# A change to a kernel

A Trainium2 kernel in raw Bass. Each change is traced through the code before it is run; then its result is given, and at the end why.

## The inputs

From the reference program:

~~~python
D_MODEL = 1024
BATCH = 1
SEQ = 2048
DEPTH = 1
DEC_BATCH = 8
DEC_SEQ = 1
PAST_LEN = 16384
PAGE_SIZE = 128
ML_HEADS = 4
ML_DK = D_MODEL // 8
ML_DV = D_MODEL // 8
ML_WIDTH = ML_HEADS * ML_DV
ML_QK_WIDTH = ML_HEADS * ML_DK
ML_CHUNK = 128
CM_HEADS = 4
CM_HEAD_DIM = D_MODEL // 8
CM_WIDTH = CM_HEADS * CM_HEAD_DIM
CM_CHUNK = 128
MIX_WIDTH = ML_WIDTH + CM_WIDTH
IN_SIZES = (ML_QK_WIDTH, ML_QK_WIDTH, ML_WIDTH, ML_WIDTH, ML_HEADS, ML_HEADS, CM_WIDTH, CM_WIDTH)
N_IN = sum(IN_SIZES)
D_FF = -(-8 * D_MODEL // (3 * 256)) * 256
N_MOD = 6
EPS = 1e-6
kernel_name = "hybrid_mlstm_chunkmlp_decode_step"
_drawn_inputs = setup_inputs
def setup_inputs(seed: int = 0) -> dict:
    key = jax.random.key(seed)
    ks = jax.random.split(key, 24)
    f = jnp.float32
    nrm = lambda k_, s: jax.random.normal(k_, s, f)
    inp = {}
    inp['x_prompt'] = nrm(ks[0], (BATCH, SEQ, D_MODEL))
    inp['x_sample'] = nrm(ks[1], (DEC_BATCH, DEC_SEQ, D_MODEL))
    inp['c_prompt'] = nrm(ks[2], (BATCH, D_MODEL))
    inp['c_sample'] = nrm(ks[3], (DEC_BATCH, D_MODEL))
    inp['state_mlstm_C'] = 0.5 * nrm(ks[4], (DEPTH, DEC_BATCH, ML_HEADS, ML_DV, ML_DK))
    inp['state_mlstm_n'] = 0.5 * nrm(ks[5], (DEPTH, DEC_BATCH, ML_HEADS, ML_DK))
    inp['state_mlstm_m'] = nrm(ks[6], (DEPTH, DEC_BATCH, ML_HEADS))
    inp['w_ada'] = nrm(ks[7], (DEPTH, D_MODEL, N_MOD * D_MODEL)) * D_MODEL ** -0.5
    inp['b_ada'] = 0.02 * nrm(ks[8], (DEPTH, N_MOD * D_MODEL))
    inp['g_norm1'] = 1.0 + 0.05 * nrm(ks[9], (DEPTH, D_MODEL))
    inp['w_in'] = nrm(ks[10], (DEPTH, D_MODEL, N_IN)) * D_MODEL ** -0.5
    f_bias = jnp.broadcast_to(jnp.linspace(3.0, 6.0, ML_HEADS, dtype=f), (DEPTH, ML_HEADS))
    i_bias = 0.1 * nrm(ks[11], (DEPTH, ML_HEADS))
    inp['b_gate'] = jnp.concatenate([i_bias, f_bias + 0.05 * nrm(ks[12], (DEPTH, ML_HEADS))], axis=-1)
    inp['g_mlstm_head'] = 1.0 + 0.05 * nrm(ks[13], (DEPTH, ML_HEADS, ML_DV))
    inp['ln_v_g'] = 1.0 + 0.05 * nrm(ks[14], (DEPTH, CM_HEADS, CM_HEAD_DIM))
    inp['ln_v_b'] = 0.02 * nrm(ks[15], (DEPTH, CM_HEADS, CM_HEAD_DIM))
    inp['w_s'] = nrm(ks[16], (DEPTH, CM_HEADS, CM_CHUNK, CM_CHUNK)) * CM_CHUNK ** -0.5
    inp['b_s'] = 1.0 + 0.1 * nrm(ks[17], (DEPTH, CM_HEADS, CM_CHUNK))
    inp['w_out'] = nrm(ks[18], (DEPTH, MIX_WIDTH, D_MODEL)) * MIX_WIDTH ** -0.5
    inp['g_norm2'] = 1.0 + 0.05 * nrm(ks[19], (DEPTH, D_MODEL))
    inp['w_gate_up'] = nrm(ks[20], (DEPTH, D_MODEL, 2 * D_FF)) * D_MODEL ** -0.5
    inp['w_down'] = nrm(ks[21], (DEPTH, D_FF, D_MODEL)) * D_FF ** -0.5
    inp['g_final'] = 1.0 + 0.05 * nrm(ks[22], (D_MODEL,))
    return inp
def setup_inputs(seed=0):
    import zlib
    import numpy as np
    out = dict(_drawn_inputs(seed))
    spreads = {}
    factors = {'g_mlstm_head': 4.37, 'ln_v_b': 2.856}
    for name, (base, spread) in spreads.items():
        noise = np.random.default_rng([zlib.crc32(name.encode()), seed]).standard_normal(out[name].shape)
        drawn = base * np.exp(spread * noise) if base else spread * noise
        out[name] = __import__('jax').numpy.asarray(drawn.astype(out[name].dtype))
    for name, factor in factors.items():
        out[name] = (out[name] * factor).astype(out[name].dtype)
    return out
~~~

## The kernel

This version passes the check below. Parts that the changes do not touch are left out, as marked.

~~~python
from contextlib import ExitStack
import concourse.bass as bass
from concourse import mybir
F32 = mybir.dt.float32
F32R = mybir.dt.float32r
BF16 = mybir.dt.bfloat16
ALU = mybir.AluOpType
ACT = mybir.ActivationFunctionType
AX = mybir.AxisListType
P = 128
D = 1024
KT = D // P
SEQ = 2048
BLK = 512
NBLK = SEQ // BLK
TT = BLK // P
H = 4
HW = H * P
NB = 8
# ... lines 20 to 22 left out
FT = DFF // P
N_IN = 6 * HW + 2 * H
Q0, K0, V0, O0, GATE0 = 0, HW, 2 * HW, 3 * HW, 4 * HW
U0 = GATE0 + 2 * H
S0 = U0 + HW
EPS = 1e-6
QSCALE = float(P) ** -0.5
MASKED = -1.0e30
IN_COLS = [c0 + P * i for c0 in (V0, K0, Q0, S0, O0, U0) for i in range(H)]
N_WIN = len(IN_COLS)
# ... lines 33 to 37 left out
ND = len(DOWN_K)
NSLAB = S_DOWN + ND * KT
# ... lines 40 to 45 stand in the diff
    def __init__(self, sem, per=0, before=0):
        self.sem, self.per, self.before = sem, per, before
    def at(self, blk, n):
        return blk * self.per + (self.before + n)
def hybrid_step(nc, x_prompt, x_sample, c_prompt, c_sample, state_C, state_n, state_m, w_ada, b_ada,
# ... lines 51 to 54 left out
    with ctx:
        base = 16512
        def place(name, shape, dt, at):
            return nc.alloc_sbuf_tensor_at(name, shape, dt, offset=base + at)
# ... lines 59 to 68 left out
        act_hi, U = new("act_hi", [P, FT, BLK], F32R)
        act_lo, _ = new("act_lo", [P, FT, BLK], F32R)
        x_sb, X = new("x_sb", [P, TT, D], F32)
        x1, X1 = new("x1", [P, TT, D], F32)
        work, WK = new("work", [P, 4, BLK], F32)
        raw, _ = new("raw", [P, 2, KT, P], F32)
        w_hi, WH = new("w_hi", [P, 2, KT, P], F32R)
        w_lo, WL = new("w_lo", [P, 2, KT, P], F32R)
        kb = 1024
# ... lines 78 to 96 left out
        CT, _ = new("CT", [P, H, P], F32)
        NT, _ = new("NT", [P, H], F32)
        modS, _ = new("modS", [P, 4, KT, NB], F32)
        xsT, _ = new("xsT", [P, KT, NB], F32)
        s_mix, _ = new("s_mix", [P, 2 * H, 2, NB], F32R)
# ... lines 102 to 109 left out
        ident, _ = new("ident", [P, P], F32)
# ... lines 111 to 113 left out
        prmT, _ = new("prmT", [P, NPR], F32)
# ... lines 115 to 118 left out
        onerow, _ = new("onerow", [P, P], F32)
# ... lines 120 to 127 left out
        WD, _ = new("WD", [P, TT, H], F32)
        dd, _ = new("dd", [P, 4, H], F32)
        SS, _ = new("SS", [P, TT, H], F32)
# ... lines 131 to 133 left out
        MV, _ = new("MV", [P, TT, H, 2], F32)
# ... lines 135 to 153 left out
        s_y = beside("s_y", [D])
        assert s_off[0] <= TT * D * 4
        stage = place("stage", [P, 4, KT * 512], F32, U)
# ... lines 157 to 187 stand in the diff
        T = bank[2:4]
        SP_, EP_, N1, N2 = bank[4:8]
        VST_BANK = [T[0], T[1], N1, N2]
        ML_BANK = [T[0], T[1], SP_, EP_]
# ... lines 192 to 194 left out
        def sem(name):
            if name not in sems:
                sems[name] = ctx.enter_context(nc.semaphore(name))
            return sems[name]
        def signal(name, per, before=0):
# ... lines 200 to 261 left out
        def each_head(ap, n=P):
            return ap.unsqueeze(2).broadcast_to([ap.shape[0], ap.shape[1], n])
# ... lines 264 to 322 left out
        def _(pool):
# ... lines 324 to 345 left out
            def power(done, out, src, width, rows):
                pool.tensor_tensor(out, src, half[0:rows, 0:width], ALU.pow).then_inc(done, 1)
# ... lines 348 to 351 left out
            def root(blk, n):
                pool.wait_ge(ms.sem, ms.at(blk, n + 1))
                power(rs.sem, rrt[:, :], msq[:, :], TT, P)
            pool.wait_ge(sem("half_set"), 1)
# ... lines 356 to 366 stand in the diff
                        pool.wait_ge(col_done.sem, col_done.at(blk, 1))
                    else:
# ... lines 369 to 373 left out
                for src_done, src, root_done, roots, x, done in (
# ... lines 375 to 377 left out
                    power(root_done.sem, by_row(roots), by_row(src), TT * H, P)
                    pool.wait_ge(root_done.sem, root_done.at(blk, 1))
                    v = x[:, :, :, :].rearrange("p c h e -> p (c h) e")
                    pool.tensor_tensor(v, v, each_head(by_row(roots)), ALU.mult).then_inc(done.sem, 1)
# ... lines 382 to 384 left out
                if not last:
# ... lines 386 to 389 left out
                    pool.sem_inc(x_next.sem, 1)
# ... lines 391 to 398 left out
                if not last:
                    pool.sem_inc(x1_free.sem, 1)
            def sample_root(n):
# ... lines 402 to 407 stand in the diff
            pool.dma_start(m_prompt[0].rearrange("o h -> h o"), mst[0:H, 0:1]).then_inc(sem("fin_out"), 16)
            pool.wait_ge(sem("fin_set"), 1)
# ... lines 410 to 414 left out
        def _(act):
            def fetch(name, dst, src, single=False):
                act.dma_start(dst, src, allow_slow_non_contiguous=single).then_inc(sem(name), 16)
# ... lines 418 to 458 left out
            def sample_squares(done):
                act.activation(tmp[0:NB, :], xs[0:NB, :], ACT.Square, accum_out=sm["sums"][:, :])\
                    .then_inc(done, 1)
            act.wait_ge(sem("xs_in"), 16)
# ... lines 463 to 496 stand in the diff
                    act.wait_ge(slab_used.sem, slab_used.at(blk, s - 1) + j)
                act.activation(w_hi[:, s % 2], raw[:, s % 2], ACT.Copy).then_inc(hi_done.sem, 1)
            def norm_tile(blk, n, k, a_col, b_col):
                act.wait_ge(trx.sem, trx.at(blk, n * KT + k + 1))
                act.wait_ge(h_ready.sem, h_ready.at(blk, n * KT + k - 1))
                act.activation(work[:, 2 + k % 2], NT_BANK[k % 4][:, :], ACT.Identity,
                               scale=a_col[:, k:k + 1], bias=b_col[:, k:k + 1]).then_inc(h32.sem, 1)
            def mix_slab(blk, s):
                h = s % H
                dst, f, scale = [(vT, ACT.Copy, 1.0), (kT, ACT.Copy, 1.0), (qT, ACT.Copy, QSCALE),
# ... lines 507 to 509 left out
                act.activation(dst[:, h, :], G[s % 2][:, :], f, scale=scale).then_inc(evac.sem, 1)
            def gate_log(blk):
                act.wait_ge(row_n.sem, row_n.at(blk, 1))
                act.activation(rows[0:H, 3, :], rows[0:H, 2, :], ACT.Exp).then_inc(row_e.sem, 1)
                act.wait_ge(row_e.sem, row_e.at(blk, 1))
                act.activation(rows[0:H, 4, :], rows[0:H, 3, :], ACT.Ln, bias=1.0).then_inc(row_l.sem, 1)
            def gate_weights(blk):
                act.wait_ge(row_m.sem, row_m.at(blk, 1))
                for c in range(TT):
                    t = slice(c * P, (c + 1) * P)
                    act.activation(RT[32:32 + H, t], rows[0:H, 6, t], ACT.Exp, scale=-1.0,
                                   bias=mst[0:H, c:c + 1])
                    act.activation(RT[96:96 + H, t], RT[0:H, t], ACT.Exp,
                                   bias=R1[0:H, (c + 1) * P - 1:(c + 1) * P])
                act.activation(RT[64:64 + H, :], rows[0:H, 7, :], ACT.Exp, scale=-1.0)\
                    .then_inc(rt_ready.sem, 1)
            def chunk_a(blk, c):
# ... lines 527 to 529 left out
                act.activation(k_tm[:, :, :], T[0][:, :], ACT.Copy).then_inc(ktm_done.sem, 1)
                act.wait_ge(a_done.sem, a_done.at(blk, c + 1))
                if c > 0:
                    act.wait_ge(p_ready.sem, p_ready.at(blk, c))
                for h in range(H):
# ... lines 535 to 546 stand in the diff
                            .then_inc(gv_done.sem, 1)
                    elif step == "SO":
                        act.wait_ge(evac.sem, evac.at(blk, 5 * H))
                        act.activation(sigT[:, :, :], sigT[:, :, :], ACT.Sigmoid).then_inc(so_done.sem, 1)
# ... lines 551 to 554 left out
                    elif step[:-1] == "V":
                        c = int(step[1])
                        act.wait_ge(vtr.sem, vtr.at(blk, c + 1))
                        act.activation(v_tm[:, c], T[c % 2][:, :], ACT.Copy).then_inc(vtm_done.sem, 1)
# ... lines 559 to 613 left out
            def out_gate(blk, i, u, done, step, first, gates, g0):
                act.wait_ge(slab_used.sem, slab_used.at(blk, done) + i * step)
                act.wait_ge(ztr.sem, ztr.at(blk, first + u - 1) + i * 2)
                act.activation(work[:, u % 2], G[u % 2][:, :], ACT.Copy,
                               scale=gates[:, bass.ds(i * 2 + (g0 + u), 1)]).then_inc(evac.sem, 1)
            split_hi(0, 0, used=False)
# ... lines 620 to 627 stand in the diff
            fetch("ys_out", y_sample.rearrange("b s d -> (b s) d"), s_y[0:NB, :])
            act.wait_ge(sem("ys_out"), 16)
        @block.vector
        def _(ve):
# ... lines 632 to 634 left out
            def link(ins):
                at["n"] += 1
                ins.then_inc(chain.sem, 1)
                if at["blk"] is None:
                    ve.wait_ge(chain.sem, at["n"])
                else:
                    ve.wait_ge(chain.sem, chain.at(at["blk"], at["n"]))
            def round_off(n):
                while at["n"] < n:
                    k = min(n - at["n"], 100)
                    ve.sem_inc(chain.sem, k)
# ... lines 646 to 651 left out
            ve.memset(onerow[:, :], 1.0).then_inc(sem("ones"), 1)
# ... lines 653 to 657 left out
            ve.tensor_copy(sel8[:, :, :], each_head(ident[0:NB, 0:NB])).then_inc(sem("sel8_set"), 1)
# ... lines 659 to 703 left out
            def sample_norm(sums, mean, root, gain):
                ve.wait_ge(sem(sums), 1)
                ve.tensor_scalar(sm["mean2"][:, :], sm["sums"][:, :], 1.0 / D, EPS, ALU.mult, ALU.add)\
                    .then_inc(sem(mean), 1)
# ... lines 708 to 724 left out
            for j, (c, n) in enumerate(thin_in_cols):
                ve.wait_ge(thin_used.sem, thin_used.at(0, TH_IN + j + 1))
                link(ve.tensor_copy(proj[:, c:c + n], G[(TH_IN + j) % 2][0:NB, 0:n]))
                ve.sem_inc(thin_ev.sem, 1)
            q8, k8, v8 = (proj[:, c:c + HW] for c in (Q0, K0, V0))
            by_head = lambda a: a.rearrange("b (h e) -> b h e", h=H)
# ... lines 731 to 832 stand in the diff
                                 ALU.subtract).then_inc(lo_done.sem, 1)
            def split_vector(dst_hi, dst_lo, src):
                link(ve.tensor_copy(dst_hi, src))
                return ve.tensor_tensor(dst_lo, src, dst_hi.bitcast(F32), ALU.subtract)
# ... lines 837 to 851 left out
            def gate_scans(blk):
# ... lines 853 to 862 left out
                for c in range(TT):
                    t = slice(c * P, (c + 1) * P)
                    last = (c + 1) * P - 1
# ... lines 866 to 884 left out
            def chunk_b(blk, c):
                wi = col[:, c, 32:32 + H]
                em = col[:, c, 64:64 + H]
# ... lines 888 to 909 left out
            def vs_stats(blk):
# ... lines 911 to 920 left out
                mean = MV[:, :, :, 0].rearrange("p c h -> p (c h)")
# ... lines 922 to 1001 left out
            def sample_up():
                halves(SP_, FT, s_g[:, :, :])
                halves(EP_, FT, s_u[:, :, :])
                ve.sem_inc(sem("s_up"), 1)
# ... lines 1006 to 1017 stand in the diff
                        chunk_a(blk, int(step[1]))
                    elif step[0] == "B":
                        chunk_b(blk, int(step[1]))
                    elif step[:-1] == "CU":
# ... lines 1022 to 1030 left out
                with ve.Fori(0, FT) as i:
                    split_lo(blk, S_UP + 1, j=i * 2)
                    ve.wait_ge(evac.sem, evac.at(blk, N_WIN + N_OUT + 1) + i)
# ... lines 1034 to 1056 left out
                if last:
                    sample_scaled(2, s_x2[:, :, :])
                    ve.tensor_tensor(s_h32[:, :, :], s_t[:, :, :], each_head(prmT[:, PR_GF:PR_GF + KT], NB),
# ... lines 1060 to 1066 stand in the diff
            ve.tensor_copy(work[:, 0], T[0][:, :])
            ve.tensor_copy(work[0:H, 1, 0:P], T[1][0:H, 0:P]).then_inc(sem("fin_set"), 1)
# ... lines 1069 to 1073 left out
        def _(pe):
            mm = pe.matmul
            pe.sem_inc(thin_used.sem, 4)
# ... lines 1077 to 1089 left out
            pe.sem_inc(thin_ev.sem, 2)
# ... lines 1091 to 1095 left out
            pe.transpose(T[1][:, 0:NPR], prm[:, :], ident[0:NPR, 0:NPR]).then_inc(sem("prm_ps"), 1)
# ... lines 1097 to 1124 left out
            pe.wait_ge(sem("h1T_set"), 1)
            for j, (c, n) in enumerate(thin_in_cols):
# ... lines 1127 to 1159 stand in the diff
                for n, (k, r) in enumerate(tiles):
                    if before_tile is not None:
                        before_tile(k)
                    last = n == len(tiles) - 1
# ... lines 1164 to 1191 left out
            def gates(blk):
                pe.wait_ge(h32.sem, h32.at(blk, 0))
                for k in range(KT):
                    w = slice(36 * k, 36 * k + P)
                    pe.wait_ge(h_ready.sem, h_ready.at(blk, k + 1 - KT))
                    mm(EP_[:, :], gw_lo[:, w], hT_hi[:, k, :], start=k == 0, stop=False)
                    mm(EP_[:, :], gw_hi[:, w], hT_lo[:, k, :], start=False, stop=False)
# ... lines 1199 to 1204 stand in the diff
                ins.then_inc(col_ps.sem, 1)
            def decays(blk):
# ... lines 1207 to 1309 left out
            pe.sem_inc(zadd.sem, 2)
            pe.sem_inc(h_ready.sem, 2)
            pe.sem_inc(evac.sem, 1)
            pe.sem_inc(gated.sem, 1)
            pe.sem_inc(silu_done.sem, 1)
            pe.sem_inc(ct_done.sem, 1)
# ... lines 1316 to 1326 stand in the diff
                        v_tokens(blk, int(step[1]))
                    elif step[0] == "A":
                        chunk_a(blk, int(step[1]))
                    elif step[0] == "B":
# ... lines 1331 to 1350 left out
                with pe.Fori(0, FT // 2) as half_i:
                    for pair in range(2):
                        slabs, n = half_i * 4, half_i * 2
                        slab_ready(blk, S_UP + 2 * pair, slabs)
                        pe.wait_ge(evac.sem, evac.at(blk, N_WIN + N_OUT + pair) + n)
# ... lines 1356 to 1368 left out
                def down_gemm(n, u, i):
                    pe.wait_ge(evac.sem, evac.at(blk, N_WIN + N_OUT + FT + n - 1) + i * 2)
                    for q, (k0, k1) in enumerate(DOWN_K):
# ... lines 1372 to 1379 left out
                        if last:
                            if n == 0 and q == 0:
                                pe.wait_ge(sem("s_act_set"), 1)
                            ins = sample_product(s_columns(N2, n, i * 2), q % 2, s_act, tiles,
                                                 start=q == 0, stop=q == ND - 1)
                        ins.then_inc(slab_used.sem, 1)
                output(blk, KT, N_WIN + N_OUT + FT, down_gemm,
# ... lines 1387 to 1393 stand in the diff
            for h in range(H):
                pe.transpose(T[0][:, h * P:(h + 1) * P], CT[:, h, :], ident[:, :])
            pe.transpose(T[1][0:H, 0:P], NT[:, :], ident[:, :]).then_inc(sem("fin_ps"), 1)
# ... lines 1397 to 1423 left out
~~~

## The check

Each version is built for the chip and then run in the instruction-level simulator with its race detector on. The run must end, and the outputs must be finite and agree with the reference within bounds. A version can fail by a data race, a semaphore race, a deadlock, NaN or inf, wrong values, a read of memory that it has not written, or a refusal by the build. The simulator fills memory that was never written with NaN and refuses most reads of bytes that still belong to an earlier tile.

## Change 1, to the kernel above

~~~diff
--- before.py
+++ after.py
@@ -40,6 +40,8 @@
 PRE = [0, 1, 2, 3, "R1", 4, "V0", "R2", 5, "V1", "R3", 6, "V2", 7, "R4", "V3", 8, 9, "COL", 10, "WD", 11]
 MIX = ["A0", 12, "B0", 13, "A1", 14, "B1", 15, "GV", "A2", 16, "B2", 17, "VST", 18, "A3", 19, "SO", "B3",
        20, "CMS", "CU0", 21, "CU1", "ML", 22, "CU2", 23, "CU3"]
+FIRST = {0: ("SG",), 1: ("SW", "SB"), 2: ("SC",), 3: ("SV",), 4: ("SH", "C0"), 5: ("C1", "C2"), 6: ("C3",),
+         7: ("C4", "C5"), 8: ("C6",), 9: ("C7",), 10: ("SN",), 11: ("SX",)}
 PR_G1, PR_G2, PR_HEAD, PR_LNG, PR_GF = 0, 8, 16, 20, 24
 NPR = 32
 class Signal:
@@ -157,31 +159,31 @@
         proj = place("proj", [NB, N_IN], F32, U + 64 * kb)
         mod = place("mod", [R, NMOD * D], F32, HT)
         hTs = place("hTs", [P, KT, R], F32, HT + 24 * kb)
-        mixTs = place("mixTs", [P, 2 * H, NB], F32, WL + 7 * kb)
+        mixTs = place("mixTs", [P, 2 * H, NB], F32, X1 + 15 * kb + 768)
         prm = place("prm", [NPR, P], F32, HT + 27 * kb)
         C0 = place("C0", [P, NB, H, P], F32, U + 48 * kb)
         hrow = place("hrow", [NB, D], F32, X1)
-        g1b = place("g1b", [NB, D], F32, X1 + 4 * kb)
-        sel8 = place("sel8", [NB, NB, P], F32, X1 + 8 * kb)
-        lnrow = place("lnrow", [NB, 2, HW], F32, X1 + 12 * kb)
+        g1b = place("g1b", [NB, D], F32, WL)
+        sel8 = place("sel8", [NB, NB, P], F32, X1 + 4 * kb)
+        lnrow = place("lnrow", [NB, 2, HW], F32, U + 77 * kb)
         xs = place("xs", [R, D], F32, WK)
-        tmp = place("tmp", [P, D], F32, WK + 4 * kb)
+        tmp = place("tmp", [P, D], F32, U + 84 * kb)
         w_raw = place("w_raw", [P, H, P], F32, WH)
         gw_raw = place("gw_raw", [P, KT * 36 + 92], F32, WH + 2 * kb)
         lnb_lh = place("lnb_lh", [2, H, P], F32, WH + 4 * kb)
         cmb_rh = place("cmb_rh", [2, H, P], F32, WH + 6 * kb)
-        n0 = place("n0", [NB, H, P], F32, WL)
-        bcx = place("bcx", [NB, 4, H, NB], F32, WL + 2 * kb)
-        colq = place("colq", [P, 16, H, NB], F32, WL + 3 * kb)
+        n0 = place("n0", [NB, H, P], F32, X1 + 8 * kb)
+        bcx = place("bcx", [NB, 4, H, NB], F32, X1 + 14 * kb)
+        colq = place("colq", [P, 16, H, NB], F32, U + 81 * kb)
         sm = {}
-        sm_at = [WL + 5 * kb]
+        sm_at = [X1 + 14 * kb + 512]
         for n, w in (("g", 8), ("bg", 8), ("nA", 4), ("e", 4), ("l", 4), ("lf", 4), ("mi", 4), ("m", 4),
                      ("m0", 4), ("em", 4), ("qk", 4), ("nq", 4), ("den", 4), ("den2", 4), ("quant", 16),
                      ("sums", 1), ("mean2", 1), ("r", 1), ("w00", 4), ("bs0", 4), ("mean", 4), ("var", 4),
                      ("rv", 4)):
             sm[n] = place("sm_" + n, [NB, w], F32, sm_at[0])
             sm_at[0] += 32 if w <= 8 else 64
-        assert sm_at[0] <= WL + 7 * kb
+        assert sm_at[0] <= X1 + 15 * kb + 768
         assert base + top[0] <= 229344, top[0]
         bank = [ctx.enter_context(nc.psum_tensor(f"bank{i}", [P, 512], F32)) for i in range(8)]
         G = bank[0:2]
@@ -356,11 +358,6 @@
             root(0, -1)
             pool.wait_ge(sem("ms1s"), 1)
             power(sem("r1s"), sm["r"][:, :], sm["mean2"][:, :], 1, NB)
-            pool.wait_ge(sem("vars"), 1)
-            power(sem("rvs"), sm["rv"][:, :], sm["var"][:, :], H, NB)
-            pool.wait_ge(sem("msml"), 1)
-            power(sem("rmls"), colq[:, 9].rearrange("p h b -> p (h b)"),
-                  colq[:, 8].rearrange("p h b -> p (h b)"), H * NB, P)
             def pool_block(blk, last):
                 for c in range(TT):
                     if c == 0:
@@ -402,6 +399,11 @@
                 pool.wait_ge(sem("s_mean"), n)
                 power(sem("s_root"), s_r[:, :], s_ms[:, :], NB, P)
             pool.sem_inc(x1_free.sem, 1)
+            pool.wait_ge(sem("vars"), 1)
+            power(sem("rvs"), sm["rv"][:, :], sm["var"][:, :], H, NB)
+            pool.wait_ge(sem("msml"), 1)
+            power(sem("rmls"), colq[:, 9].rearrange("p h b -> p (h b)"),
+                  colq[:, 8].rearrange("p h b -> p (h b)"), H * NB, P)
             with pool.Fori(0, NBLK - 1) as blk:
                 pool_block(blk, False)
             pool_block(NBLK - 1, True)
@@ -463,34 +465,42 @@
             sample_squares(sem("ss1s"))
             act.wait_ge(thin_used.sem, thin_used.at(0, N_ADA + 4))
             fetch("C_in", C0[:, :, :, :], state_C[0].rearrange("b h e d -> e b h d"))
-            act.wait_ge(sem("nAs"), 1)
-            act.activation(sm["e"][:, :], sm["nA"][:, :], ACT.Exp).then_inc(sem("es"), 1)
-            act.wait_ge(sem("es"), 1)
-            act.activation(sm["l"][:, :], sm["e"][:, :], ACT.Ln, bias=1.0).then_inc(sem("ls"), 1)
-            act.wait_ge(sem("wargs"), 1)
-            act.activation(sm["quant"][:, 4:12], sm["quant"][:, 4:12], ACT.Exp).then_inc(sem("wexp"), 1)
-            act.activation(sm["em"][:, :], sm["m"][:, :], ACT.Exp, scale=-1.0).then_inc(sem("wexp"), 1)
-            fetch("small_out", m_sample[0], sm["m"][:, :])
-            act.activation(proj[:, U0:U0 + 2 * HW], proj[:, U0:U0 + 2 * HW], ACT.Gelu_apprx_tanh)\
-                .then_inc(sem("gelus"), 1)
-            act.wait_ge(sem("oTs"), 1)
-            act.activation(colq[:, 10], colq[:, 1], ACT.Sigmoid).then_inc(sem("sigs"), 1)
-            act.wait_ge(sem("n_new"), 1)
-            fetch("small_out", n_sample[0], n0[:, :, :])
-            act.wait_ge(sem("wv_set"), 1)
-            for b in range(NB):
-                act.wait_ge(sem("qkb"), b + 1)
-                if b > 0:
-                    act.wait_ge(sem("C_upd"), b)
-                for h in range(H):
-                    ins = act.activation(tmp[:, HW + h * P:HW + (h + 1) * P],
-                                         bank[4 + b % 2][:, h * P:(h + 1) * P], ACT.Copy,
-                                         scale=colq[:, 3, h, b:b + 1])
-                ins.then_inc(sem("vk_set"), 1)
-            act.wait_ge(sem("C_upd"), NB)
-            fetch("thin_out", C_sample[0].rearrange("b h e d -> e b h d"), C0[:, :, :, :])
-            act.wait_ge(sem("vs_new"), 1)
-            fetch("thin_out", vs_sample[0].rearrange("b s h e -> (b s) (h e)"), proj[:, S0:S0 + HW])
+            def for_samples(step):
+                if step == "SG":
+                    act.wait_ge(sem("nAs"), 1)
+                    act.activation(sm["e"][:, :], sm["nA"][:, :], ACT.Exp).then_inc(sem("es"), 1)
+                    act.wait_ge(sem("es"), 1)
+                    act.activation(sm["l"][:, :], sm["e"][:, :], ACT.Ln, bias=1.0).then_inc(sem("ls"), 1)
+                elif step == "SW":
+                    act.wait_ge(sem("wargs"), 1)
+                    act.activation(sm["quant"][:, 4:12], sm["quant"][:, 4:12], ACT.Exp)\
+                        .then_inc(sem("wexp"), 1)
+                    act.activation(sm["em"][:, :], sm["m"][:, :], ACT.Exp, scale=-1.0)\
+                        .then_inc(sem("wexp"), 1)
+                    fetch("small_out", m_sample[0], sm["m"][:, :])
+                elif step == "SB":
+                    act.activation(proj[:, U0:U0 + 2 * HW], proj[:, U0:U0 + 2 * HW], ACT.Gelu_apprx_tanh)\
+                        .then_inc(sem("gelus"), 1)
+                elif step == "SC":
+                    act.wait_ge(sem("oTs"), 1)
+                    act.activation(colq[:, 10], colq[:, 1], ACT.Sigmoid).then_inc(sem("sigs"), 1)
+                    act.wait_ge(sem("n_new"), 1)
+                    fetch("small_out", n_sample[0], n0[:, :, :])
+                elif step == "SN":
+                    act.wait_ge(sem("vs_new"), 1)
+                    fetch("thin_out", vs_sample[0].rearrange("b s h e -> (b s) (h e)"), proj[:, S0:S0 + HW])
+                    act.wait_ge(sem("C_upd"), NB)
+                    fetch("thin_out", C_sample[0].rearrange("b h e d -> e b h d"), C0[:, :, :, :])
+                elif step[0] == "C":
+                    b = int(step[1])
+                    act.wait_ge(sem("wv_set"), 1)
+                    act.wait_ge(sem("qkb"), b + 1)
+                    if b > 0:
+                        act.wait_ge(sem("C_upd"), b)
+                    for h in range(H):
+                        ins = act.activation(tmp[:, HW + h * P:HW + (h + 1) * P], N2[:, h * P:(h + 1) * P],
+                                             ACT.Copy, scale=colq[:, 3, h, b:b + 1])
+                    ins.then_inc(sem("vk_set"), 1)
             def split_hi(blk, s, used=True, j=0):
                 act.wait_ge(raw_in[s % 2].sem, raw_in[s % 2].at(blk, 16 * (s // 2 + 1)) + j * 8)
                 if used:
@@ -535,12 +545,16 @@
                     ins = act.activation(E_sb[:, h, :], EP_[:, h * P:(h + 1) * P], ACT.Exp,
                                          bias=col[:, c, h:h + 1])
                 ins.then_inc(e_done.sem, 1)
-            def act_block(blk, last):
+            def act_block(blk, last, first=False):
                 for step in PRE + MIX:
                     if isinstance(step, int):
+                        if first and step == N_WIN // 2:
+                            act.wait_ge(sem("thin_out"), 32)
                         mix_slab(blk, step)
                         if step + 2 <= N_WIN:
                             split_hi(blk, step + 2)
+                        for piece in FIRST.get(step, ()) if first else ():
+                            for_samples(piece)
                     elif step == "GV":
                         act.wait_ge(evac.sem, evac.at(blk, 4 * H))
                         act.activation(vsT[:, :, :], vsT[:, :, :], ACT.Gelu_apprx_tanh)\
@@ -620,8 +634,8 @@
             for k in range(KT):
                 norm_tile(0, -1, k, A1, modT[:, 0:KT])
             split_hi(0, 1, used=False)
-            act.wait_ge(sem("thin_out"), 32)
-            with act.Fori(0, NBLK - 1) as blk:
+            act_block(0, False, first=True)
+            with act.Fori(1, NBLK - 1) as blk:
                 act_block(blk, False)
             act_block(NBLK - 1, True)
             act.wait_ge(sem("s_done"), 1)
@@ -731,102 +745,115 @@
             wi8, wg8, s8, rd8 = (sm["quant"][:, 4 * i:4 * i + 4] for i in (1, 2, 0, 3))
             g = sm["g"]
             ve.sem_inc(sem("proj_set"), 1)
-            link(ve.tensor_tensor(g[:, :], proj[:, GATE0:GATE0 + 2 * H], sm["bg"][:, :], ALU.add))
-            ve.scalar_tensor_tensor(out=sm["nA"][:, :], in0=g[:, H:2 * H], scalar=-1.0, in1=g[:, H:2 * H],
-                                    op0=ALU.mult, op1=ALU.min).then_inc(sem("nAs"), 1)
-            ve.wait_ge(sem("ls"), 1)
-            link(ve.scalar_tensor_tensor(out=sm["lf"][:, :], in0=g[:, H:2 * H], scalar=0.0,
-                                         in1=sm["l"][:, :], op0=ALU.min, op1=ALU.subtract))
-            link(ve.tensor_tensor(sm["mi"][:, :], sm["lf"][:, :], sm["m0"][:, :], ALU.add))
-            link(ve.tensor_tensor(sm["m"][:, :], sm["mi"][:, :], g[:, 0:H], ALU.max))
-            ve.tensor_tensor(wi8, sm["mi"][:, :], sm["m"][:, :], ALU.subtract)
-            ve.tensor_tensor(wg8, g[:, 0:H], sm["m"][:, :], ALU.subtract).then_inc(sem("wargs"), 1)
-            link(ve.tensor_tensor(tmp[0:NB, 0:HW], q8, k8, ALU.mult))
-            ve.tensor_reduce(sm["qk"][:, :], by_head(tmp[0:NB, 0:HW]), AX.X, ALU.add)
-            link(ve.tensor_tensor(tmp[0:NB, HW:2 * HW], n0[:, :, :].rearrange("b h e -> b (h e)"), q8,
-                                  ALU.mult))
-            link(ve.tensor_reduce(sm["nq"][:, :], by_head(tmp[0:NB, HW:2 * HW]), AX.X, ALU.add))
-            ve.wait_ge(sem("wexp"), 2)
-            ve.scalar_tensor_tensor(out=s8, in0=sm["qk"][:, :], scalar=QSCALE, in1=wg8, op0=ALU.mult,
-                                    op1=ALU.mult)
-            link(ve.scalar_tensor_tensor(out=sm["den"][:, :], in0=sm["nq"][:, :], scalar=QSCALE, in1=wi8,
-                                         op0=ALU.mult, op1=ALU.mult))
-            link(ve.tensor_tensor(sm["den2"][:, :], sm["den"][:, :], s8, ALU.add))
-            link(ve.scalar_tensor_tensor(out=sm["den"][:, :], in0=sm["den2"][:, :], scalar=-1.0,
-                                         in1=sm["den2"][:, :], op0=ALU.mult, op1=ALU.max))
-            link(ve.tensor_tensor(sm["den2"][:, :], sm["den"][:, :], sm["em"][:, :], ALU.max))
-            link(ve.reciprocal(rd8, sm["den2"][:, :]))
-            ve.tensor_tensor(n0[:, :, :], n0[:, :, :], each_head(wi8), ALU.mult)
-            link(ve.tensor_tensor(by_head(tmp[0:NB, 0:HW]), by_head(k8), each_head(wg8), ALU.mult))
-            ve.tensor_tensor(n0[:, :, :], n0[:, :, :], by_head(tmp[0:NB, 0:HW]), ALU.add)\
-                .then_inc(sem("n_new"), 1)
-            for i in range(4):
-                ins = ve.tensor_tensor(bcx[:, i, :, :],
-                                       ident[0:NB, 0:NB].unsqueeze(1).broadcast_to([NB, H, NB]),
-                                       sm["quant"][:, 4 * i:4 * i + 4].unsqueeze(2)
-                                       .broadcast_to([NB, H, NB]), ALU.mult)
-            ins.then_inc(sem("bcx_set"), 1)
-            ve.wait_ge(sem("bc_ps"), 1)
-            ve.tensor_copy(colq[:, 12:16, :, :].rearrange("p a h b -> p (a h b)"), EP_[:, 0:4 * H * NB])
-            ve.wait_ge(sem("vo_ps"), 1)
-            ve.tensor_copy(colq[:, 0:2, :, :].rearrange("p a h b -> p (a h b)"), N2[:, 0:2 * H * NB])\
-                .then_inc(sem("oTs"), 1)
-            ve.wait_ge(sem("oTs"), 1)
             sT, wiT, wgT, rdT = (colq[:, 12 + i] for i in range(4))
-            ve.tensor_tensor(colq[:, 3], colq[:, 0], wgT, ALU.mult).then_inc(sem("wv_set"), 1)
             vs8, u8 = proj[:, S0:S0 + HW], proj[:, U0:U0 + HW]
             ta, tb = hrow[:, 0:HW], hrow[:, HW:2 * HW]
-            ve.wait_ge(sem("gelus"), 1)
-            link(ve.tensor_reduce(sm["mean"][:, :], by_head(vs8), AX.X, ALU.add))
-            link(ve.tensor_scalar(sm["den"][:, :], sm["mean"][:, :], 1.0 / P, None, ALU.mult))
-            link(ve.tensor_tensor(by_head(vs8), by_head(vs8), each_head(sm["den"][:, :]), ALU.subtract))
-            link(ve.tensor_tensor(ta, vs8, vs8, ALU.mult))
-            link(ve.tensor_reduce(sm["mean"][:, :], by_head(ta), AX.X, ALU.add))
-            ve.tensor_scalar(sm["var"][:, :], sm["mean"][:, :], 1.0 / P, EPS, ALU.mult, ALU.add)\
-                .then_inc(sem("vars"), 1)
-            ve.wait_ge(sem("rvs"), 1)
-            link(ve.tensor_tensor(by_head(vs8), by_head(vs8), each_head(sm["rv"][:, :]), ALU.mult))
-            link(ve.tensor_tensor(vs8, vs8, lnrow[:, 0, :], ALU.mult))
-            link(ve.tensor_tensor(vs8, vs8, lnrow[:, 1, :], ALU.add))
-            ve.sem_inc(sem("vs_new"), 1)
-            link(ve.tensor_tensor(by_head(ta), by_head(vs8), each_head(sm["w00"][:, :]), ALU.mult))
-            link(ve.tensor_tensor(by_head(tb), by_head(ta), each_head(sm["bs0"][:, :]), ALU.add))
-            ve.tensor_tensor(ta, tb, u8, ALU.mult).then_inc(sem("hcm"), 1)
-            ve.wait_ge(sem("C_in"), 16)
-            for b in range(NB):
-                ve.wait_ge(sem("qkb"), b + 1)
-                Qb = T[b % 2][:, :].rearrange("p (h d) -> p h d", h=H)
-                t0 = tmp[:, 0:HW].rearrange("p (h d) -> p h d", h=H)
-                t1 = tmp[:, HW:2 * HW].rearrange("p (h d) -> p h d", h=H)
-                link(ve.tensor_tensor(t0, C0[:, b], Qb, ALU.mult))
-                ve.tensor_reduce(colq[:, 2, :, b], t0, AX.X, ALU.add)
-                link(ve.tensor_tensor(C0[:, b], C0[:, b], each_head(wiT[:, :, b]), ALU.mult))
-                ve.wait_ge(sem("vk_set"), b + 1)
-                ve.tensor_tensor(C0[:, b], C0[:, b], t1, ALU.add).then_inc(sem("C_upd"), 1)
-            ve.wait_ge(sem("C_upd"), NB)
-            ve.tensor_tensor(colq[:, 4], colq[:, 0], sT, ALU.mult)
-            link(ve.scalar_tensor_tensor(out=colq[:, 5], in0=colq[:, 2], scalar=QSCALE, in1=wiT,
-                                         op0=ALU.mult, op1=ALU.mult))
-            link(ve.tensor_tensor(colq[:, 6], colq[:, 4], colq[:, 5], ALU.add))
-            link(ve.tensor_tensor(colq[:, 11], colq[:, 6], rdT, ALU.mult))
-            ve.tensor_tensor(colq[:, 7], colq[:, 11], colq[:, 11], ALU.mult).then_inc(sem("sqml"), 1)
-            ve.wait_ge(sem("ssml_ps"), 1)
-            ve.tensor_scalar(colq[:, 8].rearrange("p h b -> p (h b)"), N1[:, 0:H * NB], 1.0 / P, EPS,
-                             ALU.mult, ALU.add).then_inc(sem("msml"), 1)
-            ve.wait_ge(sem("rmls"), 1)
-            ve.wait_ge(sem("sigs"), 1)
-            link(ve.tensor_tensor(colq[:, 6], colq[:, 11], colq[:, 9], ALU.mult))
-            for h in range(H):
-                ve.scalar_tensor_tensor(out=mixTs[:, h, :], in0=colq[:, 6, h, :],
-                                        scalar=prmT[:, PR_HEAD + h:PR_HEAD + h + 1],
-                                        in1=colq[:, 10, h, :], op0=ALU.mult, op1=ALU.mult)
-            ve.wait_ge(sem("hcm_ps"), 1)
-            link(ve.tensor_copy(mixTs[:, H:2 * H, :].rearrange("p h b -> p (h b)"), N2[:, 64:64 + H * NB]))
-            link(ve.tensor_copy(s_mix[:, :, 0, :], mixTs[:, :, :]))
-            ve.tensor_tensor(s_mix[:, :, 1, :], mixTs[:, :, :], s_mix[:, :, 0, :].bitcast(F32), ALU.subtract)\
-                .then_inc(sem("s_mix_set"), 1)
-            ve.wait_ge(sem("s_mix_set"), 1)
-            ve.wait_ge(sem("small_out"), 32)
+            def for_samples(step):
+                if step == "SG":
+                    link(ve.tensor_tensor(g[:, :], proj[:, GATE0:GATE0 + 2 * H], sm["bg"][:, :], ALU.add))
+                    ve.scalar_tensor_tensor(out=sm["nA"][:, :], in0=g[:, H:2 * H], scalar=-1.0, in1=g[:, H:2 * H],
+                                            op0=ALU.mult, op1=ALU.min).then_inc(sem("nAs"), 1)
+                elif step == "SW":
+                    ve.wait_ge(sem("ls"), 1)
+                    link(ve.scalar_tensor_tensor(out=sm["lf"][:, :], in0=g[:, H:2 * H], scalar=0.0,
+                                                 in1=sm["l"][:, :], op0=ALU.min, op1=ALU.subtract))
+                    link(ve.tensor_tensor(sm["mi"][:, :], sm["lf"][:, :], sm["m0"][:, :], ALU.add))
+                    link(ve.tensor_tensor(sm["m"][:, :], sm["mi"][:, :], g[:, 0:H], ALU.max))
+                    ve.tensor_tensor(wi8, sm["mi"][:, :], sm["m"][:, :], ALU.subtract)
+                    ve.tensor_tensor(wg8, g[:, 0:H], sm["m"][:, :], ALU.subtract).then_inc(sem("wargs"), 1)
+                    link(ve.tensor_tensor(tmp[0:NB, 0:HW], q8, k8, ALU.mult))
+                    ve.tensor_reduce(sm["qk"][:, :], by_head(tmp[0:NB, 0:HW]), AX.X, ALU.add)
+                    link(ve.tensor_tensor(tmp[0:NB, HW:2 * HW], n0[:, :, :].rearrange("b h e -> b (h e)"), q8,
+                                          ALU.mult))
+                    link(ve.tensor_reduce(sm["nq"][:, :], by_head(tmp[0:NB, HW:2 * HW]), AX.X, ALU.add))
+                    ve.wait_ge(sem("wexp"), 2)
+                    ve.scalar_tensor_tensor(out=s8, in0=sm["qk"][:, :], scalar=QSCALE, in1=wg8, op0=ALU.mult,
+                                            op1=ALU.mult)
+                    link(ve.scalar_tensor_tensor(out=sm["den"][:, :], in0=sm["nq"][:, :], scalar=QSCALE, in1=wi8,
+                                                 op0=ALU.mult, op1=ALU.mult))
+                    link(ve.tensor_tensor(sm["den2"][:, :], sm["den"][:, :], s8, ALU.add))
+                    link(ve.scalar_tensor_tensor(out=sm["den"][:, :], in0=sm["den2"][:, :], scalar=-1.0,
+                                                 in1=sm["den2"][:, :], op0=ALU.mult, op1=ALU.max))
+                    link(ve.tensor_tensor(sm["den2"][:, :], sm["den"][:, :], sm["em"][:, :], ALU.max))
+                    link(ve.reciprocal(rd8, sm["den2"][:, :]))
+                    ve.tensor_tensor(n0[:, :, :], n0[:, :, :], each_head(wi8), ALU.mult)
+                    link(ve.tensor_tensor(by_head(tmp[0:NB, 0:HW]), by_head(k8), each_head(wg8), ALU.mult))
+                    ve.tensor_tensor(n0[:, :, :], n0[:, :, :], by_head(tmp[0:NB, 0:HW]), ALU.add)\
+                        .then_inc(sem("n_new"), 1)
+                elif step == "SB":
+                    for i in range(4):
+                        ins = ve.tensor_tensor(bcx[:, i, :, :],
+                                               ident[0:NB, 0:NB].unsqueeze(1).broadcast_to([NB, H, NB]),
+                                               sm["quant"][:, 4 * i:4 * i + 4].unsqueeze(2)
+                                               .broadcast_to([NB, H, NB]), ALU.mult)
+                    ins.then_inc(sem("bcx_set"), 1)
+                elif step == "SC":
+                    ve.wait_ge(sem("bc_ps"), 1)
+                    ve.tensor_copy(colq[:, 12:16, :, :].rearrange("p a h b -> p (a h b)"), SP_[:, 128:128 + 4 * H * NB])
+                    ve.wait_ge(sem("vo_ps"), 1)
+                    ve.tensor_copy(colq[:, 0:2, :, :].rearrange("p a h b -> p (a h b)"), SP_[:, 0:2 * H * NB])\
+                        .then_inc(sem("oTs"), 1)
+                    ve.wait_ge(sem("oTs"), 1)
+                    ve.tensor_tensor(colq[:, 3], colq[:, 0], wgT, ALU.mult).then_inc(sem("wv_set"), 1)
+                elif step == "SV":
+                    ve.wait_ge(sem("gelus"), 1)
+                    link(ve.tensor_reduce(sm["mean"][:, :], by_head(vs8), AX.X, ALU.add))
+                    link(ve.tensor_scalar(sm["den"][:, :], sm["mean"][:, :], 1.0 / P, None, ALU.mult))
+                    link(ve.tensor_tensor(by_head(vs8), by_head(vs8), each_head(sm["den"][:, :]), ALU.subtract))
+                    link(ve.tensor_tensor(ta, vs8, vs8, ALU.mult))
+                    link(ve.tensor_reduce(sm["mean"][:, :], by_head(ta), AX.X, ALU.add))
+                    ve.tensor_scalar(sm["var"][:, :], sm["mean"][:, :], 1.0 / P, EPS, ALU.mult, ALU.add)\
+                        .then_inc(sem("vars"), 1)
+                elif step == "SH":
+                    ve.wait_ge(sem("rvs"), 1)
+                    link(ve.tensor_tensor(by_head(vs8), by_head(vs8), each_head(sm["rv"][:, :]), ALU.mult))
+                    link(ve.tensor_tensor(vs8, vs8, lnrow[:, 0, :], ALU.mult))
+                    link(ve.tensor_tensor(vs8, vs8, lnrow[:, 1, :], ALU.add))
+                    ve.sem_inc(sem("vs_new"), 1)
+                    link(ve.tensor_tensor(by_head(ta), by_head(vs8), each_head(sm["w00"][:, :]), ALU.mult))
+                    link(ve.tensor_tensor(by_head(tb), by_head(ta), each_head(sm["bs0"][:, :]), ALU.add))
+                    ve.tensor_tensor(ta, tb, u8, ALU.mult).then_inc(sem("hcm"), 1)
+                    ve.wait_ge(sem("hcm_ps"), 1)
+                    ve.tensor_copy(mixTs[:, H:2 * H, :].rearrange("p h b -> p (h b)"),
+                                   SP_[:, 64:64 + H * NB]).then_inc(sem("hcm_read"), 1)
+                elif step == "SN":
+                    ve.wait_ge(sem("C_upd"), NB)
+                    ve.tensor_tensor(colq[:, 4], colq[:, 0], sT, ALU.mult)
+                    link(ve.scalar_tensor_tensor(out=colq[:, 5], in0=colq[:, 2], scalar=QSCALE, in1=wiT,
+                                                 op0=ALU.mult, op1=ALU.mult))
+                    link(ve.tensor_tensor(colq[:, 6], colq[:, 4], colq[:, 5], ALU.add))
+                    link(ve.tensor_tensor(colq[:, 11], colq[:, 6], rdT, ALU.mult))
+                    ve.tensor_tensor(colq[:, 7], colq[:, 11], colq[:, 11], ALU.mult).then_inc(sem("sqml"), 1)
+                    ve.wait_ge(sem("ssml_ps"), 1)
+                    ve.tensor_scalar(colq[:, 8].rearrange("p h b -> p (h b)"), N1[:, 0:H * NB], 1.0 / P, EPS,
+                                     ALU.mult, ALU.add).then_inc(sem("msml"), 1)
+                elif step == "SX":
+                    ve.wait_ge(sem("rmls"), 1)
+                    ve.wait_ge(sem("sigs"), 1)
+                    link(ve.tensor_tensor(colq[:, 6], colq[:, 11], colq[:, 9], ALU.mult))
+                    for h in range(H):
+                        ins = ve.scalar_tensor_tensor(out=mixTs[:, h, :], in0=colq[:, 6, h, :],
+                                                      scalar=prmT[:, PR_HEAD + h:PR_HEAD + h + 1],
+                                                      in1=colq[:, 10, h, :], op0=ALU.mult, op1=ALU.mult)
+                    link(ins)
+                    ve.wait_ge(sem("hcm_read"), 1)
+                    link(ve.tensor_copy(s_mix[:, :, 0, :], mixTs[:, :, :]))
+                    ve.tensor_tensor(s_mix[:, :, 1, :], mixTs[:, :, :], s_mix[:, :, 0, :].bitcast(F32), ALU.subtract)\
+                        .then_inc(sem("s_mix_set"), 1)
+                elif step[0] == "C":
+                    ve.wait_ge(sem("C_in"), 16)
+                    b = int(step[1])
+                    ve.wait_ge(sem("qkb"), b + 1)
+                    Qb = N1[:, :].rearrange("p (h d) -> p h d", h=H)
+                    t0 = tmp[:, 0:HW].rearrange("p (h d) -> p h d", h=H)
+                    t1 = tmp[:, HW:2 * HW].rearrange("p (h d) -> p h d", h=H)
+                    link(ve.tensor_tensor(t0, C0[:, b], Qb, ALU.mult))
+                    ve.tensor_reduce(colq[:, 2, :, b], t0, AX.X, ALU.add)
+                    link(ve.tensor_tensor(C0[:, b], C0[:, b], each_head(wiT[:, :, b]), ALU.mult))
+                    ve.wait_ge(sem("vk_set"), b + 1)
+                    ve.tensor_tensor(C0[:, b], C0[:, b], t1, ALU.add).then_inc(sem("C_upd"), 1)
+                    if b == NB - 1:
+                        ve.wait_ge(sem("small_out"), 32)
             def split_lo(blk, s, j=0):
                 ve.wait_ge(hi_done.sem, hi_done.at(blk, s + 1) + j)
                 ve.tensor_tensor(w_lo[:, s % 2], raw[:, s % 2], w_hi[:, s % 2].bitcast(F32),
@@ -1006,12 +1033,14 @@
                 ve.wait_ge(sem("s_silu"), 1)
                 link(ve.tensor_tensor(s_a[:, :, :], s_g[:, :, :], s_u[:, :, :], ALU.mult))
                 split_vector(s_act[:, :, 0, :], s_act[:, :, 1, :], s_a[:, :, :]).then_inc(sem("s_act_set"), 1)
-            def ve_block(blk, last):
+            def ve_block(blk, last, first=False):
                 at["blk"], at["n"] = blk, 0
                 for step in PRE + MIX:
                     if isinstance(step, int):
                         if step + 2 <= N_WIN:
                             split_lo(blk, step + 2)
+                        for piece in FIRST.get(step, ()) if first else ():
+                            for_samples(piece)
                     elif step in handlers:
                         handlers[step](blk)
                     elif step[0] == "A":
@@ -1060,7 +1089,8 @@
                                      ALU.mult).then_inc(sem("s_y_set"), 1)
                 else:
                     round_off(BLK_CHAIN)
-            with ve.Fori(0, NBLK - 1) as blk:
+            ve_block(0, False, first=True)
+            with ve.Fori(1, NBLK - 1) as blk:
                 ve_block(blk, False)
             ve_block(NBLK - 1, True)
             ve.wait_ge(sem("fin_ps"), 1)
@@ -1127,33 +1157,39 @@
                 t = TH_IN + j
                 pe.wait_ge(thin_ev.sem, thin_ev.at(0, t - 1))
                 thin(t, G[t % 2][0:NB, 0:n], hTs[:, :, 0:NB], 0, KT, n)
-            pe.wait_ge(sem("proj_set"), 1)
-            for i, c0 in enumerate((V0, O0)):
-                for h in range(H):
-                    ins = pe.transpose(N2[:, (i * H + h) * NB:(i * H + h + 1) * NB],
-                                       proj[:, c0 + h * P:c0 + (h + 1) * P], ident[0:NB, 0:NB])
-            ins.then_inc(sem("vo_ps"), 1)
-            pe.wait_ge(sem("bcx_set"), 1)
-            mm(EP_[:, 0:4 * H * NB], onerow[0:NB, :], bcx[:, :, :, :].rearrange("p a h b -> p (a h b)"),
-               start=True, stop=True).then_inc(sem("bc_ps"), 1)
-            pe.wait_ge(sem("oTs"), 1)
-            pe.wait_ge(sem("sel8_set"), 1)
-            for b in range(NB):
-                if b >= 2:
-                    pe.wait_ge(sem("C_upd"), b - 1)
-                mm(T[b % 2][:, :], sel8[:, b, :], proj[:, Q0:Q0 + HW], start=True, stop=True)
-                mm(bank[4 + b % 2][:, :], sel8[:, b, :], proj[:, K0:K0 + HW], start=True, stop=True)\
-                    .then_inc(sem("qkb"), 1)
-                if b == 1:
+            def for_samples(step):
+                if step == "SG":
+                    pe.wait_ge(sem("proj_set"), 1)
+                    for i, c0 in enumerate((V0, O0)):
+                        for h in range(H):
+                            ins = pe.transpose(SP_[:, (i * H + h) * NB:(i * H + h + 1) * NB],
+                                               proj[:, c0 + h * P:c0 + (h + 1) * P], ident[0:NB, 0:NB])
+                    ins.then_inc(sem("vo_ps"), 1)
+                elif step == "SB":
+                    pe.wait_ge(sem("bcx_set"), 1)
+                    mm(SP_[:, 128:128 + 4 * H * NB], onerow[0:NB, :],
+                       bcx[:, :, :, :].rearrange("p a h b -> p (a h b)"), start=True, stop=True)\
+                        .then_inc(sem("bc_ps"), 1)
+                elif step == "SH":
+                    pe.wait_ge(sem("oTs"), 1)
                     pe.wait_ge(sem("hcm"), 1)
                     for h in range(H):
-                        ins = pe.transpose(N2[:, 64 + h * NB:64 + (h + 1) * NB], hrow[:, h * P:(h + 1) * P],
+                        ins = pe.transpose(SP_[:, 64 + h * NB:64 + (h + 1) * NB], hrow[:, h * P:(h + 1) * P],
                                            ident[0:NB, 0:NB])
                     ins.then_inc(sem("hcm_ps"), 1)
-            pe.wait_ge(sem("sqml"), 1)
-            mm(N1[:, 0:H * NB], onerow[:, :], colq[:, 7].rearrange("p h b -> p (h b)"), start=True,
-               stop=True).then_inc(sem("ssml_ps"), 1)
-            pe.wait_ge(sem("s_mix_set"), 1)
+                elif step == "SN":
+                    pe.wait_ge(sem("sqml"), 1)
+                    mm(N1[:, 0:H * NB], onerow[:, :], colq[:, 7].rearrange("p h b -> p (h b)"), start=True,
+                       stop=True).then_inc(sem("ssml_ps"), 1)
+                elif step[0] == "C":
+                    b = int(step[1])
+                    if b == 0:
+                        pe.wait_ge(sem("sel8_set"), 1)
+                    else:
+                        pe.wait_ge(sem("C_upd"), b)
+                    mm(N1[:, :], sel8[:, b, :], proj[:, Q0:Q0 + HW], start=True, stop=True)
+                    mm(N2[:, :], sel8[:, b, :], proj[:, K0:K0 + HW], start=True, stop=True)\
+                        .then_inc(sem("qkb"), 1)
             pe.sem_inc(slab_used.sem, 1)
             pe.sem_inc(ztr.sem, 2)
             def product(out, slot, rhs_hi, rhs_lo, tiles, start=True, stop=True, before_tile=None):
@@ -1199,6 +1235,7 @@
                     ins = mm(EP_[:, :], gw_hi[:, w], hT_hi[:, k, :], start=False, stop=k == KT - 1)
                 ins.then_inc(gates_ps.sem, 1)
             def columns(blk):
+                pe.wait_ge(sem("hcm_read"), 1)
                 pe.wait_ge(rt_ready.sem, rt_ready.at(blk, 1))
                 for c in range(TT):
                     ins = pe.transpose(SP_[:, c * P:(c + 1) * P], RT[:, c * P:(c + 1) * P], ident[:, :])
@@ -1316,11 +1353,15 @@
             handlers = {"R1": gates, "COL": columns, "WD": decays, "VST": vs_tokens, "CMS": spatial,
                         "ML": finish_heads}
             norm_out(0, -1, x_sb, range(KT))
-            def pe_block(blk, last):
+            def pe_block(blk, last, first=False):
+                if last:
+                    pe.wait_ge(sem("s_mix_set"), 1)
                 gates(blk)
                 for step in PRE + MIX:
                     if isinstance(step, int):
                         mix_slab(blk, step)
+                        for piece in FIRST.get(step, ()) if first else ():
+                            for_samples(piece)
                     elif step in ("COL", "WD", "VST", "CMS", "ML"):
                         handlers[step](blk)
                     elif step[0] == "V":
@@ -1387,7 +1428,8 @@
                        None if last else lambda ks: norm_out(blk, 1, x_sb, ks))
                 if last:
                     sample_sum()
-            with pe.Fori(0, NBLK - 1) as blk:
+            pe_block(0, False, first=True)
+            with pe.Fori(1, NBLK - 1) as blk:
                 pe_block(blk, False)
             pe_block(NBLK - 1, True)
             pe.wait_ge(zadd.sem, zadd.at(NBLK - 1, 2 * KT))
~~~

### Trace

1. Hunks in order.
 - `FIRST` maps steps 0 to 11 to sample pieces.
 - Placement: `mixTs`, `sel8`, `n0`, `bcx` and `sm_*` go to X1; `g1b` to WL; `lnrow`, `colq` and `tmp` to U+77, U+81 and U+84 kb.
 - Pool: the `rvs` and `rmls` powers move behind `x1_free`.
 - Scalar: sample code becomes `for_samples`; `vk_set` reads N2; block 0 is peeled, with a `thin_out` wait at step 12.
 - Vector: the same split, reading SP_ and N1; new `hcm_read`.
 - Tensor: the same split; `columns` waits `hcm_read`; the last block waits `s_mix_set`.
 - Loops run over blocks 1 and 2.

2. Bytes in X1 (16 KiB, `x1` is 4*1024*4). `hrow` 0-4, `sel8` 8*128*4 = 4 KiB at 4-8, `n0` 2 KiB at 8-10, `bcx` 4*4*8*4 = 512 bytes at 14-14.5. `sm` has 22 narrow entries and one 64-byte entry: 704+64 = 768, ending at 15.25 kb, below the asserted 15.75. `mixTs` is 256 bytes, ending exactly at 16 kb. No overlap.

3. Bytes in U. FT = 2816/128 = 22, so `act_hi` and `act_lo` take 44 KiB each and U ends at 88 kb. `C0` 48-64, `proj` 64 to 64+12320 bytes (76.03), `lnrow` 77-81, `colq` 2 KiB at 81-83, `tmp` 84-88. `stage` ends at 64. Among printed tensors these are disjoint. Block tensors such as `vT` and `v_tm` are placed in omitted lines, so whether any shares U above 48 kb cannot be settled here.

4. `g1b` now sits on `w_lo` slot 0. Its use is in `sample_norm`, on the Vector engine; `split_lo` on the same engine overwrites it, much later: the thin projection copies between are linked and depend on the normalised rows. Ordered. The old tenants of WL have all left, which is what permits `split_lo(0, 0)` before the sample work ends.

5. `tmp` left WK+4 kb, which is work slots 2 and 3. `norm_tile` writes `work[:, 2 + k % 2]`, and in block 0's prologue this now precedes the sample pieces; the move removes that clash. `xs` remains in slots 0 and 1, used again by `out_gate` after the mixer.

6. Does early `split_hi(0, 0)` trample `w_raw` and `gw_raw` in `w_hi` slot 0? Scalar has first waited `thin_used.at(0, N_ADA + 4)`. A thin input product follows `pe.wait_ge(sem("h1T_set"), 1)`, if TH_IN follows N_ADA, so Vector and Tensor are beyond much of the setup. The readers themselves are in omitted lines.

7. G banks: `mix_slab(0, 0)` runs before the `proj_set` wait of SG. Could it overwrite a thin result still unread? `gates(0)` precedes it and waits `h_ready`; Vector produces that after its `proj` copies, each linked. The last norm banks have been evacuated by then too, since `h_ready` for tile 7 needs Scalar's `h32`. So SG may write SP_, and C0 may write N1 and N2, without meeting a norm reader.

8. SP_ by piece. SG transposes into columns 0-63 (`vo_ps`); SB writes 128-255 (`bc_ps`); Vector waits both before its two copies, then `oTs`. SH on Tensor waits `oTs` and `hcm`, writes 64-95, and Vector copies with `hcm_read`. `columns`, the next printed writer, waits `hcm_read`. Same-bank reads and writes never overlap; the PSUM page of the Trainium skill makes a bank collision an error, and these waits keep the engines apart. `hcm_read` stays at 1, so later blocks pass.

9. N1 and N2, the C pieces. b=0: Tensor waits `sel8_set`, writes N1 and N2, `qkb`=1. Vector reads N1; Scalar reads N2, `vk_set`=1; Vector adds, `C_upd`=1. b=1: Tensor waits `C_upd` 1, which implies both readers are done. b=7 likewise with 7. `t1` in `tmp` is rewritten by Scalar only after `C_upd` b. SN waits `sqml`, issued after `C_upd` 8, before writing N1. `decays`, which follows on Tensor, has omitted banks and waits; Vector reads N1 before its own WD.

10. Deadlock trial. Step 0: Tensor mix 0, Scalar evacuates, `split_hi(2)`, waits `nAs`; Vector `split_lo(2)` then gives `nAs`; `es`, `ls` follow. Step 1: Vector SW waits `ls`, gives `wargs`, waits `wexp` 2; Scalar SW comes after mix 1, already computed. Then `bcx_set`, and Tensor SB. Step 2: `bc_ps`, `oTs`, `wv_set`; Scalar waits `n_new`, set in step 1. Step 5 holds C1, C2: Tensor's C2 wait needs Vector and Scalar C1, both reachable after mix 5. Each wait names the same or an earlier step.

11. Pool. It handles `vars` (step 3), `rvs` (needed by SH, step 4), `msml` (step 10), `rmls` (step 11), then `pool_block(0)`, whose first wait is `col_done`. Does step 10 need anything of `pool_block(0)`? SN uses `C_upd`, `ssml_ps`: no. WD follows SN, so a wait on Pool there also resolves.

12. DMA reads. `small_out` (m and `n0` in X1) is waited to 32 by Vector in C7, before `x1` is written. `thin_out` 32 is waited by Scalar before `mix_slab` 12. A0 precedes that wait; `k_tm` and `E_sb` places are omitted. Tensor's reads of `hrow`, `bcx`, `sel8` are confirmed by `hcm_ps`, `bc_ps`, `qkb`.

13. Chain counting. The pieces add links in block 0: SG 1, SW 12, SV 5, SH 5, C 16, SN 3, SX 3, together 45. `chain.at(blk, n)` uses a fixed per-block amount, padded by `round_off(BLK_CHAIN)`. Block 1's waits count on block 0 not exceeding BLK_CHAIN. The constant is in omitted lines; padding in units of 100 suggests slack. Not decided by printed lines.

14. Last: `s_mix_set` is awaited by Tensor at the last block, long after SX of block 0; `s_mix` has its own space. SX's link on the last of the four `mixTs` writes and the `hcm_read` wait cover its inputs.

15. Weighing: no printed line yields a fault. Remaining doubts are BLK_CHAIN and a hidden alias in U (a race). The riskiest new access is the shared SP_ bank, closed by `pe.wait_ge(sem("hcm_read"), 1)`. The forecast is a pass.

Verdict before the run: it passes the check (chance of passing: 67 in 100).

### Result

The version passed the check.

## Why change 1 passed

A near version failed with a data race:

~~~text
RaceCondition: Single-core race (core 0)
READ(mixTs_138) without proper synchronization with prior op WRITE(mixTs_138) which is DVE instruction #185, but this READ is only synchronized with DVE instructions through #184.
Prior Instruction I-2792 : DVE TensorScalarPtr wait:S[ve_chain]>=257 out=[dt.float32@mixTs_138_set:[[64, 128], [1, 8]]] in=[dt.float32@colq_153_set+192:[[512, 128], [1, 8]], dt.float32@prmT_95_set+16:[[32, 128], [1, 1]], dt.float32@colq_153_set+320:[[512, 128], [1, 8]]] op0=AluOpType.mult reverse0=False op1=AluOpType.mult reverse1=False apply_transpose=False is_tensor_scalar_addr=False is_scalar_tensor_tensor=True is_tensor_tensor_scan=False negate_second_output=False 
[cut]
~~~

From that version to this one:

~~~diff
--- before.py
+++ after.py
@@ -833,7 +833,8 @@
                     link(ve.tensor_tensor(colq[:, 6], colq[:, 11], colq[:, 9], ALU.mult))
                     for h in range(H):
-                        ve.scalar_tensor_tensor(out=mixTs[:, h, :], in0=colq[:, 6, h, :],
-                                                scalar=prmT[:, PR_HEAD + h:PR_HEAD + h + 1],
-                                                in1=colq[:, 10, h, :], op0=ALU.mult, op1=ALU.mult)
+                        ins = ve.scalar_tensor_tensor(out=mixTs[:, h, :], in0=colq[:, 6, h, :],
+                                                      scalar=prmT[:, PR_HEAD + h:PR_HEAD + h + 1],
+                                                      in1=colq[:, 10, h, :], op0=ALU.mult, op1=ALU.mult)
+                    link(ins)
                     ve.wait_ge(sem("hcm_read"), 1)
                     link(ve.tensor_copy(s_mix[:, :, 0, :], mixTs[:, :, :]))
~~~

The passing version holds at step SX, where the order of `mixTs` changed. In the kernel before the change, four unlinked `scalar_tensor_tensor` writes fill `mixTs[:, 0:H]`. A linked `tensor_copy` from N2 into the other half follows, and only then does `s_mix` read the whole tile. That copy's `link` raises `ve_chain` and waits on it, so it also covered the four writes in front of it.

The change moves that copy to step SH, where it signals `hcm_read`. Without `link(ins)`, nothing in SX then stands between the writes and the read except `ve.wait_ge(sem("hcm_read"), 1)`, which was met steps earlier and says nothing about them.

The near version lacks `link(ins)`. Its message names DVE #185, writing `mixTs` with `prmT` at +16, which is h = 0, after a wait on `ve_chain` at 257. The read is ordered only through #184. The reader is cut off; likely it is `ve.tensor_copy(s_mix[:, :, 0, :], mixTs[:, :, :])`. Linking the last of the four in-order writes restores the wait.

The rule is stated by the Trainium skill's VectorE page: the DRAIN does not make a same-engine read-after-write safe. The checker applies it too. The ordering in SP_, N1 and N2 rests on their semaphores, which the trace followed.

On a chip. No chip run of this version is shown, and a pass in the simulator leaves that open.

The trace in hindsight. The forecast was right. Step 3 is false where it calls its listed tensors disjoint: `stage` takes 4*8*512*4 bytes, 64 KiB from U, so it covers the 48-64 kb of `C0`. That overlap is older than the change, and `act.wait_ge(thin_used.sem, thin_used.at(0, N_ADA + 4))` stands before the `C_in` fetch, so the forecast does not turn on it. Step 14 holds the deciding line, "SX's link on the last of the four `mixTs` writes", but gives it half a sentence and does not say that the moved copy used to do this work. Step 15 instead ranks SP_ and `hcm_read` as the riskiest access.

Recounted: 22 narrow entries and one of 64 bytes make 768; `mixTs` ends at 16 KiB of X1; the added links are 1 + 12 + 5 + 5 + 16 + 3 + 3 = 45.

Steps 3, 6, 7, 9, 12 and 13 rested partly on left-out lines. The pass settles, for the simulator, the BLK_CHAIN doubt and the possible alias in U.

To carry over. When a linked instruction is moved out of a same-engine sequence, check which earlier unlinked writes its wait also covered, and that a wait still stands between those writes and their first reader.
